# A change to a kernel

A Trainium2 kernel in raw Bass. Each change is traced through the code before it is run; then its result is given, and at the end why.

## The inputs

From the reference program:

~~~python
D_MODEL = 1024
BATCH = 1
SEQ = 512
DEPTH = 1
N_META = 16
BLOCK = 128
N_PAD = BLOCK - N_META
EPS = 1e-6
N_BRANCH = 4
SB_DIM = 64
SB_HEADS = D_MODEL // 128
SB_W = SB_HEADS * SB_DIM
RET_QK = 64
RET_V = 128
RET_HEADS = D_MODEL // 256
RET_QK_W = RET_HEADS * RET_QK
RET_V_W = RET_HEADS * RET_V
RW_DIM = 64
RW_HEADS = D_MODEL // 128
RW_W = RW_HEADS * RW_DIM
RW_W_LORA = 64
RW_A_LORA = 64
RW_V_LORA = 32
RW_G_LORA = 128
RW_IN = 3 * RW_W + RW_W_LORA + RW_A_LORA + RW_G_LORA
RW_LN_EPS = 64e-5
SW_DIM = 64
SW_QH = D_MODEL // 128
SW_KVH = SW_QH // 4
SW_G = SW_QH // SW_KVH
SW_Q_W = SW_QH * SW_DIM
SW_KV_W = SW_KVH * SW_DIM
WINDOW = 128
D_FF = 4 * D_MODEL
IN_SIZES = (SB_W, SB_W, SB_W,
            RET_QK_W, RET_QK_W, RET_V_W, RET_V_W,
            RW_IN,
            SW_Q_W, SW_KV_W, SW_KV_W,
            N_BRANCH * D_MODEL)
N_IN = 3 * SB_W + 2 * RET_QK_W + 2 * RET_V_W + RW_IN + SW_Q_W + 2 * SW_KV_W + N_BRANCH * D_MODEL
def setup_inputs(seed: int = 0) -> dict:
    key = jax.random.key(seed)
    keys = list(jax.random.split(key, 40))
    f32 = jnp.float32
    D = D_MODEL
    def nrm(shape, scale):
        return jax.random.normal(keys.pop(), shape, f32) * scale
    def gain(shape):
        return 1.0 + nrm(shape, 0.05)
    return {
        'x': nrm((BATCH, SEQ, D), 1.0),
        'meta': nrm((N_META, D), 1.0),
        'norm1_g': gain((DEPTH, D)),
        'w_in': nrm((DEPTH, D, N_IN), D ** -0.5),
        'rw_mu': jax.random.uniform(keys.pop(), (DEPTH, RW_IN), f32),
        'rw_w0': jax.random.uniform(keys.pop(), (DEPTH, RW_W), f32, -6.0, -1.0),
        'rw_w2': nrm((DEPTH, RW_W_LORA, RW_W), 0.5 * RW_W_LORA ** -0.5),
        'rw_a0': nrm((DEPTH, RW_W), 0.5),
        'rw_a2': nrm((DEPTH, RW_A_LORA, RW_W), 0.5 * RW_A_LORA ** -0.5),
        'rw_g2': nrm((DEPTH, RW_G_LORA, RW_W), RW_G_LORA ** -0.5),
        'rw_kk': 1.0 + nrm((DEPTH, RW_W), 0.1),
        'rw_ka': 1.0 + nrm((DEPTH, RW_W), 0.1),
        'rw_rk': nrm((DEPTH, RW_HEADS, RW_DIM), 0.1),
        'rw_ln_g': gain((DEPTH, RW_W)),
        'rw_ln_b': nrm((DEPTH, RW_W), 0.02),
        'rw_v0': nrm((DEPTH - 1, RW_W), 0.5),
        'rw_v1': nrm((DEPTH - 1, D, RW_V_LORA), D ** -0.5),
        'rw_v2': nrm((DEPTH - 1, RW_V_LORA, RW_W), 0.5 * RW_V_LORA ** -0.5),
        'sw_qn_g': gain((DEPTH, SW_DIM)),
        'sw_kn_g': gain((DEPTH, SW_DIM)),
        'sw_sink': nrm((DEPTH, SW_QH), 0.5),
        'p_sb': nrm((DEPTH, SB_W, D), SB_W ** -0.5),
        'p_ret': nrm((DEPTH, RET_V_W, D), RET_V_W ** -0.5),
        'p_rw': nrm((DEPTH, RW_W, D), RW_W ** -0.5),
        'p_sw': nrm((DEPTH, SW_Q_W, D), SW_Q_W ** -0.5),
        'w_o': nrm((DEPTH, D, D), D ** -0.5),
        'norm2_g': gain((DEPTH, D)),
        'w_up': nrm((DEPTH, D, D_FF), D ** -0.5),
        'w_down': nrm((DEPTH, D_FF, D), 0.5 * D_FF ** -0.5),
    }
def setup_inputs(seed=0):
    import zlib
    import numpy as np
    out = dict(_drawn_inputs(seed))
    spreads = {}
    factors = {'rw_w2': 8.0,
     'rw_kk': 2.827,
     'rw_ln_g': 4.39,
     'rw_ln_b': 8.0,
     'sw_qn_g': 8.0,
     'sw_kn_g': 8.0,
     'sw_sink': 8.0,
     'norm2_g': 2.855}
    for name, (base, spread) in spreads.items():
        noise = np.random.default_rng([zlib.crc32(name.encode()), seed]).standard_normal(out[name].shape)
        drawn = base * np.exp(spread * noise) if base else spread * noise
        out[name] = __import__('jax').numpy.asarray(drawn.astype(out[name].dtype))
    for name, factor in factors.items():
        out[name] = (out[name] * factor).astype(out[name].dtype)
    return out
~~~

## The kernel

This version passes the check below. Parts that the changes do not touch are left out, as marked.

~~~python
from contextlib import ExitStack
import numpy as np
import concourse.bass as bass
from concourse import mybir
ALU = mybir.AluOpType
ACT = mybir.ActivationFunctionType
AX = mybir.AxisListType
F32 = mybir.dt.float32
F32R = mybir.dt.float32r
P = 128
D = 1024
KD = D // P
T = 512
NB = T // P
N_META = 16
MB = 32
L = MB + T
# ... lines 18 to 21 left out
HD = 64
SBH = 8
RWH = 8
RETH = 4
SWH = 8
CH = 64
# ... lines 28 to 165 left out
def build(nc, x, meta, weights, lora, consts, params, out):
    with ExitStack() as ctx:
        cursor = [SBUF_BASE]
        def place(name, shape, dt=F32, at=None):
            size = 4 * int(np.prod(shape[1:]))
            size = (size + 31) // 32 * 32
            if at is None:
                at = cursor
            t = nc.alloc_sbuf_tensor_at(name, shape, dt, offset=at[0])
            at[0] += size
            assert at[0] <= SBUF_END, (name, at[0])
            return t
# ... lines 178 to 189 left out
        at = [region]
# ... lines 191 to 195 left out
        at = [region]
# ... lines 197 to 199 left out
        KR = place("rw_kappa_r", [P, 4, 2, L], at=at)
# ... lines 201 to 212 left out
        at = [mix_at]
        KT = place("rw_k_tok", [P, T], at=at)
        BT = place("rw_b_tok", [P, T], at=at)
        VT = place("rw_v_tok", [P, T], at=at)
        FK = place("rw_wz", [P, RWH, 2, HD], at=at)
        AM = place("rw_scores", [P, RWH, 4, CH], at=at)
        XX = place("rw_x", [P, RWH, CH], at=at)
# ... lines 220 to 228 stand in the diff
        post = {k: place("rwp_" + k, [P, T], at=at) for k in ("sq", "rs", "bon")}
        top = SBUF_END - 4 * (2 * T + KD * T + KD * T + 2 * 4 * T)
        at = [top]
        gtmp = place("gtmp", [P, 2, T], at=at)
# ... lines 233 to 239 left out
        at = [sb_at]
# ... lines 241 to 250 left out
        at = [top - 4 * (2 * T + 2 * L + T) - 32]
# ... lines 252 to 258 left out
        at = [region]
# ... lines 260 to 270 left out
        at = [region]
        dsc = place("sw_scores", [P, 2, 4, MB + 2 * P], at=at)
        dpm = place("sw_probs_meta", [P, 2, 4, MB], at=at)
        dpt = place("sw_probs_t", [P, 2, 2, T], at=at)
        dpmt = place("sw_probs_meta_t", [P, 2, P], at=at)
        dvmd = place("sw_vmd", [P, 2, 4, HD], at=at)
        dst_ = place("sw_stats", [P, 2, 5, 4], at=at)
        ysw = place("sw_y", [P, 4, T // 2], at=at)
        at = [max(at[0], ret_end)]
        dq = place("sw_q", [P, 4, T], at=at)
        dk = place("sw_k", [P, L], at=at)
        dv = place("sw_v", [P, NB, P], at=at)
# ... lines 283 to 289 left out
        at = [region]
# ... lines 291 to 297 left out
        pst = ctx.enter_context(nc.psum_tensor("pst", [P, 8, 512], F32))
        def scratch(name, shape):
            return nc.dram_tensor("wait_" + name, shape, F32).ap()
        spill = {"rgate": scratch("gate", (P, KD, T)), "bq": scratch("ret_q", (P, 2, T)),
# ... lines 302 to 304 left out
                 "dv": scratch("sw_v", (P, NB, P)), "dvm": scratch("sw_vm", (MB, P))}
        def sem(name):
            return ctx.enter_context(nc.semaphore(name))
# ... lines 308 to 314 left out
        dve_step, act_step, pool_step = sem("dve_step"), sem("act_step"), sem("pool_step")
        rs_ready = sem("rs_ready")
        hn_ready = sem("hn_ready")
        ht_done = sem("ht_done")
# ... lines 319 to 325 stand in the diff
        kkr_ready, kksq_ready, kksum_done, kkclamped, rn_ready = (
            sem("kkr_ready"), sem("kksq_ready"), sem("kksum_done"), sem("kkclamped"), sem("rn_ready"))
        lg_ready, e_ready, rw_elem = sem("lg_ready"), sem("e_ready"), sem("rw_elem")
        tok_done, tok_act, tok_dve = sem("tok_done"), sem("tok_act"), sem("tok_dve")
        am_done, am_ready = sem("am_done"), sem("am_ready")
        m_ready = [sem("m_ready0"), sem("m_ready1")]
        c1_done = [sem("c1_done0"), sem("c1_done1")]
        c1_copied = [sem("c1_copied0"), sem("c1_copied1")]
        tu_done = [sem("tu_done0"), sem("tu_done1")]
# ... lines 335 to 341 stand in the diff
        yf_ready, yh_ready, yl_ready = sem("yf_ready"), sem("yh_ready"), sem("yl_ready")
        merged_ready = sem("merged_ready")
        spill_copied = sem("spill_copied")
        spill_out = [sem("spill_out0"), sem("spill_out1")]
# ... lines 346 to 374 left out
        def C(name, lo=0, hi=None, rows=P):
            a, n = CONST_AT[name]
            return cst[0:rows, a + lo:a + (n if hi is None else hi)]
        def PAR(name, t):
            a, _ = PARAM_AT[name]
            return par[:, a + t:a + t + 1]
        ident = C("ident")
        headsum = C("headsum")
# ... lines 383 to 385 left out
        def four(row):
            return row.rearrange("p (h d) -> p h d", h=4)
# ... lines 388 to 500 left out
        def _(sp):
            for b in range(NB):
                if b == NB - 1:
                    sp.wait_ge(zeros_ready, 1)
# ... lines 505 to 522 left out
        def _(pool):
            nc.gpsimd.memset(xm[:], 0.0).then_inc(zeros_ready, 1)
# ... lines 525 to 554 left out
            def sw_values():
                pool.wait_ge(yl_ready, 12)
                pool.wait_ge(rsz_zeroed, 1)
                nc.gpsimd.memset(dvmd[:], 0.0).then_inc(pool_step, 1)
                pool.wait_ge(pool_step, 2)
                for kv in range(2):
                    for j in range(4):
                        pool.dma_start(dvmd[MB * j:MB * j + MB, kv, j, :], spill["dvm"][:, HD * kv:HD * kv + HD])\
# ... lines 563 to 567 left out
            def pieces(k):
                for _ in range(k):
                    n, part, parts = PIECES[piece[0]]
                    if part == parts - 1:
                        low(UNIT_NO[units_of(JOBS[n])[0]] + W_SLOTS)
                    piece[0] += 1
            def jobs(k):
                n = PIECES[piece[0]][0]
# ... lines 576 to 583 stand in the diff
                step = level0[b] + l
                for g in range(2):
                    if l == 0:
                        pool.wait_ge(am_ready, 4 * b + 2 * g + 2)
                    if step >= 2:
                        pool.wait_ge(x_ready[g], step - 1)
                    nc.gpsimd.tensor_tensor(
                        MM[0:n, step % 2, 4 * g:4 * g + 4, 0:m], AM[0:n, 4 * g:4 * g + 4, 2, 0:m],
                        C("levels", CH * l, CH * l + m, n).unsqueeze(1).broadcast_to([n, 4, m]),
# ... lines 593 to 608 left out
        def _(act):
            steps = [0]
            def link(ins):
                ins.then_inc(act_step, 1)
                steps[0] += 1
                act.wait_ge(act_step, steps[0])
            units = [0]
            def high(upto_unit):
                while units[0] < min(upto_unit, NU):
# ... lines 618 to 621 left out
                    nc.scalar.activation(w_hi[:, u % W_SLOTS, :], raw[:, u % RAW_SLOTS, :], ACT.Copy)\
# ... lines 623 to 628 left out
            for b in list(range(NB - 1)) + [NB, NB - 1]:
                r, src = (P, xt[:, b, :]) if b < NB else (MB, xm[:])
                act.wait_ge(xb_in[b] if b < NB else x_in, 16)
                link(A(sq0[0:r], src, ACT.Square, accum_out=ss0[0:r, b:b + 1]))
                link(A(rs0[0:r, b:b + 1], ss0[0:r, b:b + 1], ACT.Ln, scale=1.0 / D, bias=EPS))
                A(rs0[0:r, b:b + 1], rs0[0:r, b:b + 1], ACT.Exp, scale=-0.5).then_inc(rs_ready, 1)
            act.wait_ge(const_in, 32)
            for k in range(KD):
                act.wait_ge(ht_done, k + 1)
                A(h_hi[:, k, MB:L], pst[:, 2 + k % 4, :], ACT.Copy, scale=PAR("norm1_g", k)).then_inc(hhi_ready, 1)
                A(h_hi[:, k, 0:MB], pst[:, 6 + k % 2, 0:MB], ACT.Copy, scale=PAR("norm1_g", k)).then_inc(hhi_ready, 1)
# ... lines 640 to 643 left out
            act.wait_ge(cbuf_zeroed, 1)
            def c_copy(i):
# ... lines 646 to 649 left out
                A(halves(cbuf[:, i % 3, 1:L + 1]), pair(job_slot(n)), ACT.Copy).then_inc(c_copied, 1)
# ... lines 651 to 691 left out
            def spill_job(n):
# ... lines 693 to 697 left out
                func, scale, rows, to = ACT.Copy, 1.0, P, spill[kind]
                if kind == "bk" or kind == "dk":
                    src, n_ = pair(s), L
                    buf_in = halves(buf)
                    dst = to[:, a, :] if kind == "bk" else to
                else:
                    n_ = T
                    if kind == "rgate":
                        func, scale, dst = ACT.Tanh, 0.5, to[:, b, :]
                    elif kind in ("bv", "dv"):
                        n_ = 2 * P if kind == "bv" else P
                        cols = slice(n_ * a, n_ * a + n_)
                        if b:
                            dst = to[:, b - 1, cols]
                        else:
                            rows, dst = MB, spill[kind + "m"][:, cols]
                    else:
                        dst = to[:, a, :]
# ... lines 716 to 719 left out
                act.dma_start(dst, buf[0:rows, 0:n_]).then_inc(spill_out[i % 2], 16)
# ... lines 721 to 734 left out
            def job(n):
# ... lines 736 to 743 left out
                if kind == "aq":
                    A(sb_q[:, a, :], one, ACT.Copy, scale=float(HD) ** -0.5).then_inc(job_out[kind], 1)
                elif kind == "ak":
                    A(halves(sb_k[:, a, :]), two, ACT.Copy).then_inc(job_out[kind], 1)
                elif kind == "gate":
                    i = kind_no(n)
                    act.wait_ge(job_out["proj"], i + 1)
                    A(gate_t[:, b, :], one, ACT.Copy).then_inc(job_out[kind], 1)
# ... lines 752 to 792 left out
            def sb_end(grp):
                for t in (2 * grp, 2 * grp + 1):
# ... lines 795 to 798 left out
                    A(y_hi[:, t, :], pst[:, 1 + 2 * (t % 2), :], ACT.Copy).then_inc(yh_ready, 1)
# ... lines 800 to 804 left out
            def ret_out(b):
                if b:
                    act.wait_ge(ro_done, b)
                    A(ro[:, :, P * (b - 1):P * b], pst[:, 7 if b % 2 else 1, :].rearrange("p (h i) -> p h i", h=RETH),
                      ACT.Copy).then_inc(ro_ready, 1)
# ... lines 810 to 814 left out
            def ret_norm(h):
# ... lines 816 to 822 left out
                A(y_hi[:, h, :], ro[:, h, :], ACT.Copy).then_inc(yh_ready, 1)
# ... lines 824 to 839 left out
            def sw_keys():
                act.wait_ge(dn_ready, 1)
                act.wait_ge(ro_done, NB)
                for kv in range(2):
                    own, other = slice(HD * kv, HD * kv + HD), slice(HD - HD * kv, P - HD * kv)
                    act.dma_start(dk2[other, kv, :], dk[own, :]).then_inc(dk2_in, 16)
# ... lines 846 to 855 left out
            def sw_turn(i):
                act.wait_ge(dpt_done, i + 1)
                A(dpt[:, i % 2, 0, :], pst[:, 1, :], ACT.Copy).then_inc(dpt_act, 1)
            def sw_out(i):
                b, kv = i // 2, i % 2
                act.wait_ge(do_done, i + 1)
                o = pst[:, 6, P:3 * P].rearrange("p (t q) -> p t q", t=2)
                if i < YSW_STEPS:
                    A(ysw[:, 2 * kv:2 * kv + 2, P * b:P * b + P], o, ACT.Copy).then_inc(ysw_ready, 1)
# ... lines 865 to 868 left out
                A(y_hi[:, 2 * kv:2 * kv + 2, P * b:P * b + P], o, ACT.Copy).then_inc(yh_ready, 1)
                if i == YSW_STEPS:
                    act.wait_ge(ysw_ready, YSW_STEPS)
                    A(y_hi[:, :, 0:P * b], ysw[:], ACT.Copy).then_inc(yh_ready, 1)
# ... lines 873 to 875 left out
            def merge_tile(k):
# ... lines 877 to 879 left out
                A(h_hi[:, k, 0:T], merged[:, k, :], ACT.Copy, scale=0.5).then_inc(m_hi, 1)
            def norm2(b):
# ... lines 882 to 884 left out
                link(A(h2n[:, b, :], x2[:, b, :], ACT.Square, accum_out=ss2[:, 0, b:b + 1]))
                link(A(ss2[:, 1, b:b + 1], ss2[:, 0, b:b + 1], ACT.Ln, scale=1.0 / D, bias=EPS))
                A(ss2[:, 1, b:b + 1], ss2[:, 1, b:b + 1], ACT.Exp, scale=-0.5).then_inc(rs2_ready, 1)
            def norm2_turn(b):
                for k in range(KD):
                    if k % 4 == 0:
                        act.wait_ge(h2t_done, 2 * b + k // 4 + 1)
                    A(h_hi[:, k, P * b:P * b + P], norm2_psum(b, k), ACT.Copy, scale=PAR("norm2_g", k))\
                        .then_inc(h2hi_ready, 1)
            nc.scalar.preload_act_table_set("exp_and_others")
            for b, (n, c0) in enumerate(rw_blocks):
                m = chunks_of(b)[0][2]
                act.wait_ge(tok_done, 4 * b + 1)
                A(FK[0:n, :, 0, :], pst[0:n, 4, :].rearrange("p (h d) -> p h d", h=RWH), ACT.Copy).then_inc(tok_act, 1)
                act.wait_ge(tok_done, 4 * b + 2)
                A(VT[0:n, :], pst[0:n, 5, :], ACT.Copy).then_inc(tok_act, 1)
                fill = RW_FILL[b]
                pieces(fill["score"])
                for l in range(levels_of[b]):
                    for g in range(2 if l else 0):
                        act.wait_ge(c1_done[g], level0[b] + l + 1)
                        A(C1[0:n, 4 * g:4 * g + 4, 0:m], four(pst[0:n, 4 + 2 * g, 0:256])[:, :, 0:m], ACT.Copy)\
                            .then_inc(c1_copied[g], 1)
                    pieces(fill["c1"][l] + fill["tu"][l])
                for g in range(2):
                    act.wait_ge(f_done, 2 * b + g + 1)
                    A(FK[0:n, 4 * g:4 * g + 4, 1, :], four(pst[0:n, 4 + 2 * g, 0:256]), ACT.Copy).then_inc(f_copied, 1)
# ... lines 912 to 927 stand in the diff
            nc.scalar.preload_act_table_set("natural_log_exp_and_others")
            def post_square(t):
                act.wait_ge(postc_ready, t + 1)
                A(post["sq"][:], KR[:, t, 0, MB:L], ACT.Square).then_inc(postq_ready, 1)
            post_square(0)
            for t in range(4):
                act.wait_ge(postv_done, t + 1)
                link(A(post["rs"][:], pst[:, 7 - 4 * (t % 2), :], ACT.Ln, scale=1.0 / HD, bias=RW_LN_EPS))
# ... lines 936 to 940 left out
                A(y_hi[:, t, :], KR[:, t, 0, MB:L], ACT.Copy).then_inc(yh_ready, 1)
# ... lines 942 to 947 left out
        def _(dve):
            steps = [0]
            def link(ins):
                ins.then_inc(dve_step, 1)
                steps[0] += 1
                dve.wait_ge(dve_step, steps[0])
            V = nc.vector
            for i, b in enumerate(list(range(NB - 1)) + [NB, NB - 1]):
# ... lines 956 to 959 left out
            a, _ = PARAM_AT["rw_w0"]
            V.tensor_scalar(half_wa[:], par[:, a:a + 8], 0.5, None, ALU.mult).then_inc(par_ready, 1)
            a, _ = PARAM_AT["rw_ka"]
            V.tensor_scalar(one_minus_ka[:], par[:, a:a + 4], -1.0, 1.0, ALU.mult, ALU.add).then_inc(par_ready, 1)
# ... lines 964 to 973 left out
            V.memset(cbuf[:, :, 0:1], 0.0).then_inc(cbuf_zeroed, 1)
            def c_mix(i, dst):
                dve.wait_ge(c_copied, i + 1)
                cur = cbuf[:, i % 3, 1:L + 1]
                link(V.tensor_tensor(cdif[:], cbuf[:, i % 3, 0:L], cur, ALU.subtract))
                V.scalar_tensor_tensor(out=dst, in0=cdif[:], scalar=PAR("rw_mu", PHASE_C[i][1]), in1=cur,
                                       op0=ALU.mult, op1=ALU.add).then_inc(c_mixed, 1)
# ... lines 981 to 984 left out
            V.tensor_scalar(SG[:], SG[:], 1.0, 0.5, ALU.add, ALU.mult).then_inc(sg_ready, 1)
            for t in range(4):
                LAM, AA, LG, LGX, KKR, T1, SQ, RN, BB, E1, E2, E3 = (tt[k][:] for k in tmp_names)
                kt, rt = KH[:, t, :], KR[:, t, 1, :]
# ... lines 989 to 1026 left out
            def job(n):
# ... lines 1028 to 1039 left out
                elif kind == "proj":
# ... lines 1041 to 1044 left out
                    if a == br_order[0]:
                        V.scalar_tensor_tensor(out=merged[:, b, :], in0=gate_t[:, b, :], scalar=1.0, in1=one,
                                               op0=ALU.add, op1=ALU.mult).then_inc(job_out[kind], 1)
                    else:
                        V.scalar_tensor_tensor(out=gtmp[:, b % 2, :], in0=gate_t[:, b, :], scalar=1.0, in1=one,
                                               op0=ALU.add, op1=ALU.mult).then_inc(job_out[kind], 1)
# ... lines 1051 to 1053 left out
                elif kind == "wo":
                    dve.wait_ge(x2_in, 16)
                    dst = x2[:, b, 2 * P * a:2 * P * a + 2 * P]
                    V.tensor_tensor(dst, pst[:, 2 * s, 0:2 * P], dst, ALU.add).then_inc(job_out[kind], 1)
# ... lines 1058 to 1064 left out
                elif kind == "down":
                    c, kk = b
                    if kk == FH // 2 - 1:
                        dve.wait_ge(dense_done, n + 1)
                        for blk in range(NB):
                            dst = x2[:, blk, T * c:T * c + T]
# ... lines 1071 to 1079 left out
            def sb_meta(grp):
                dve.wait_ge(zm_ln, grp + 1)
                V.scalar_tensor_tensor(out=sb_sm[:], in0=pst[:, 7, :], scalar=0.0, in1=sb_em[:], op0=ALU.max,
                                       op1=ALU.add).then_inc(zm_sp, 1)
            def sb_z(h):
# ... lines 1085 to 1087 left out
                V.scalar_tensor_tensor(out=halves(sb_s[:, T:SB_N]), in0=pst[:, 5:7, 0:3 * P], scalar=0.0,
                                       in1=halves(sb_e[h % 2][:, T:SB_N]), op0=ALU.max, op1=ALU.add).then_inc(z_sp, 1)
            def sb_sums(h):
# ... lines 1091 to 1098 left out
                V.tensor_tensor(sb_cs[:, P:T], sb_s[:, P:T], sb_cs[:, c1:c2], ALU.add).then_inc(z_cs, 1)
# ... lines 1100 to 1113 left out
            def ret_scores(b):
# ... lines 1115 to 1119 left out
                if b:
                    dve.wait_ge(rs_done, b)
                    m = C("ret_mask").rearrange("p (h i) -> p h i", h=RETH)
                    for par_ in range(2):
                        V.tensor_tensor(rsc[:, par_:RETH:2, :], pst[:, 5 + par_, 0:2 * P].rearrange("p (h i) -> p h i", h=2),
                                        m[:, par_:RETH:2, :], ALU.mult).then_inc(rsc_ready, 1)
            def ret_out(b):
                if b < NB:
# ... lines 1128 to 1132 left out
                    for h in range(RETH):
                        r = slice(HD * (h % 2), HD * (h % 2) + HD)
                        V.scalar_tensor_tensor(out=rsz[r, h, :], in0=rsz[r, h, :], scalar=RET_CHUNK_DECAY[h],
                                               in1=pst[r, 4, 2 * P + P * (h // 2):3 * P + P * (h // 2)],
                                               op0=ALU.mult, op1=ALU.add).then_inc(rstate, 1)
# ... lines 1138 to 1152 left out
            def sw_keys():
                dve.wait_ge(dn_ready, 1)
                dve.wait_ge(ro_done, NB)
                for kv in range(2):
                    own = slice(HD * kv, HD * kv + HD)
                    V.tensor_copy(dk2[own, kv, :], dk[own, :]).then_inc(dk2_own, 1)
            def sw_scores(i):
                b, kv = i // 2, i % 2
# ... lines 1161 to 1180 left out
                V.tensor_tensor(st[:, 2, :], st[:, 0, :], sink, ALU.add).then_inc(dmx_ready, 1)
# ... lines 1182 to 1191 left out
            def sw_turn(i):
# ... lines 1193 to 1195 left out
                V.tensor_copy(dpmt[:, i % 2, :], pst[:, 7, P:2 * P]).then_inc(dpt_dve, 1)
            def sw_out(i):
                b, kv = i // 2, i % 2
                if i < YSW_STEPS:
                    return
                ts, cols = slice(2 * kv, 2 * kv + 2), slice(P * b, P * b + P)
                dve.wait_ge(yh_ready, y_count(BRANCH_SW) + i - YSW_STEPS + (1 if i == YSW_STEPS else 2))
                V.tensor_tensor(y_lo[:, ts, cols], pst[:, 6, P:3 * P].rearrange("p (t q) -> p t q", t=2),
                                y_hi[:, ts, cols].bitcast(F32), ALU.subtract)\
# ... lines 1205 to 1224 left out
            for b, (n, c0) in enumerate(rw_blocks):
# ... lines 1226 to 1230 left out
                for g in range(2):
                    for par_ in range(2):
                        dve.wait_ge(am_done, 4 * b + 2 * g + par_ + 1)
                        V.tensor_tensor(
                            AM[0:n, 4 * g + par_:4 * g + 4:2, :, 0:m],
                            pst[0:n, 4 + 2 * g + par_, :].rearrange("p (h q c) -> p h q c", h=2, q=4)[:, :, :, 0:m],
                            four(C("rw_mask", rows=n))[:, :, 0:m].unsqueeze(1).broadcast_to([n, 2, 4, m]),
                            ALU.mult).then_inc(am_ready, 1)
                idb = C("ident_chunk", 0, m, n).unsqueeze(1).broadcast_to([n, 4, m])
                for l in range(levels_of[b]):
                    for g in range(2):
                        hs = slice(4 * g, 4 * g + 4)
                        step = level0[b] + l
                        if l == 0:
                            dve.wait_ge(m_ready[g], step + 1)
                            V.tensor_tensor(XX[0:n, hs, 0:m], MM[0:n, step % 2, hs, 0:m], idb, ALU.add)
                            dve.wait_ge(c1_done[g], step + 1)
                            V.tensor_tensor(TT[0:n, hs, 0:m], four(pst[0:n, 4 + 2 * g, 0:256])[:, :, 0:m],
                                            idb, ALU.add).then_inc(x_ready[g], 1)
# ... lines 1250 to 1252 left out
                        if l < levels_of[b] - 1:
                            V.tensor_tensor(TT[0:n, hs, 0:m], TT[0:n, hs, 0:m],
                                            four(pst[0:n, 4 + 2 * g, 256:512])[:, :, 0:m], ALU.add)
                        V.tensor_tensor(XX[0:n, hs, 0:m], XX[0:n, hs, 0:m],
                                        four(pst[0:n, 5 + 2 * g, 0:256])[:, :, 0:m], ALU.add).then_inc(x_ready[g], 1)
                        dve.wait_ge(x_ready[g], step + 1)
                for g in range(2):
                    dve.wait_ge(wz_done, 2 * b + g + 1)
                    V.tensor_copy(FK[0:n, 4 * g:4 * g + 4, :, :],
                                  pst[0:n, 5 + 2 * g, :].rearrange("p (h a d) -> p h a d", h=4, a=2)).then_inc(wz_ready, 1)
                for g in range(2):
                    ts = slice(2 * g, 2 * g + 2)
                    for ci, (_, col, _) in enumerate(chunks_of(b)):
                        c = 2 * b - 1 + ci if b else 0
                        bank = 4 + 2 * g + ci
                        dve.wait_ge(mn_done, 2 + 4 * (b - 1) + 2 * g + ci + 1 if b else g + 1)
# ... lines 1269 to 1298 stand in the diff
                V.scalar_tensor_tensor(out=KR[:, t, 0, MB:L], in0=pst[:, 4 - 3 * (t % 2), :], scalar=-1.0 / HD,
                                       in1=KR[:, t, 0, MB:L], op0=ALU.mult, op1=ALU.add).then_inc(postc_ready, 1)
            post_center(0)
            for t in range(4):
                y = KR[:, t, 0, MB:L]
# ... lines 1304 to 1308 left out
                link(V.tensor_tensor(y, y, post["rs"][:], ALU.mult))
                link(V.tensor_scalar(y, y, PAR("rw_ln_g", t), PAR("rw_ln_b", t), ALU.mult, ALU.add))
                link(V.tensor_tensor(y, y, post["bon"][:], ALU.add))
# ... lines 1312 to 1324 left out
        def _(pe):
# ... lines 1326 to 1328 left out
            def product3(out, terms, first=True, final=True):
                for i, ((lh, ll), (rh, rl)) in enumerate(terms):
# ... lines 1331 to 1340 left out
            def feature_job(job, cols, part=0, parts=1):
# ... lines 1342 to 1344 left out
                for i, (c0, c1) in enumerate(cols):
# ... lines 1346 to 1481 left out
            SB_AT = [(4, 0), (5, 0), (6, 0), (6, 2 * P)]
            def sb_z(h):
# ... lines 1484 to 1486 left out
                for kb in range(NB):
                    bank, c = SB_AT[kb]
# ... lines 1489 to 1491 left out
            def sb_arg(h):
                pe.wait_ge(z_cs, h + 1)
                for kb in range(NB):
                    bank, c = SB_AT[kb]
# ... lines 1496 to 1498 left out
                    if kb < 3:
                        rhs = (sb_s if kb == 2 else sb_cs)[:, SB_COL[kb + 1]:SB_COL[kb + 1] + w - P]
                        last = M(pst[:, bank, c + P:c + w], C("neg_ones"), rhs, start=False, stop=True,
                                 skip_group_check=True)
# ... lines 1503 to 1508 left out
                last = M(pst[:, 7, :], C("carry_meta", o, o + P), sb_cs[:, 0:T], start=False, stop=True,
                         skip_group_check=True)
                if j == 3:
                    last.then_inc(zm_arg, 1)
            def sb_o(h):
# ... lines 1514 to 1520 left out
                bank = 1 + 2 * (t % 2)
# ... lines 1522 to 1574 left out
            def ret_sum(h):
                pe.wait_ge(rsq_ready, h + 1)
                M(pst[:, 4 + h % 2, :], C("neg_ones"), rsq[:, h % 2, :], start=True, stop=True).then_inc(rss_done, 1)
            def sw_sum(i):
# ... lines 1579 to 1582 left out
                else:
                    for hf in range(2):
                        last = M(pst[:, 1 + 2 * hf, 0:HL], headsum, dsq[:, 0, HL * hf:HL * hf + HL],
                                 start=True, stop=True)
                last.then_inc(dss_done, 1)
            def sw_scores(i):
                b, kv = i // 2, i % 2
# ... lines 1590 to 1597 left out
                for j in range(4):
                    h = 4 * kv + j
                    r = slice(HD * (h % 2), HD * (h % 2) + HD)
                    o = 2 * P * (j // 2)
                    M(pst[:, 4 + j % 2, o:o + w], dq[r, h // 2, P * b:P * b + P],
                      dk2[r, kv, MB + P * (b + 1) - w:MB + P * (b + 1)], start=True, stop=True)
                if i >= 2:
                    pe.wait_ge(ysw_ready, i - 1)
                for j in range(4):
                    h = 4 * kv + j
                    r = slice(HD * (h % 2), HD * (h % 2) + HD)
                    last = M(pst[:, 6 + j % 2, MB * (j // 2):MB * (j // 2) + MB], dq[r, h // 2, P * b:P * b + P],
                             dk2[r, kv, 0:MB], start=True, stop=True)
                last.then_inc(ds_done, 1)
            def sw_turn(i):
                b = i // 2
                pe.wait_ge(dp_ready, i + 1)
                own = MB + (P if b else 0)
# ... lines 1616 to 1618 left out
                for j in range(4):
                    p_ = dsc[:, i % 2, j, :]
                    c = slice(P * j, P * j + P)
                    nc.tensor.transpose(pst[:, 1, c], p_[:, own:own + P], ident)
# ... lines 1623 to 1626 left out
            def sw_out(i):
                b, kv = i // 2, i % 2
                pe.wait_ge(dpt_act, i + 1)
                pe.wait_ge(dpt_dve, i + 1)
                if i == 0:
                    pe.wait_ge(sw_in, 48)
                    pe.wait_ge(sw_vmd_ready, 16 * 8)
# ... lines 1634 to 1648 stand in the diff
                pe.wait_ge(h2n_ready, b + 1)
                if b >= 2:
                    pe.wait_ge(h2lo_ready, KD * (b - 1))
                for k in range(KD):
                    last = nc.tensor.transpose(norm2_psum(b, k), h2n[:, b, P * k:P * k + P], ident)
# ... lines 1654 to 1657 left out
            for b, (n, c0) in enumerate(rw_blocks):
                toks = slice(c0, c0 + n)
                chunks = chunks_of(b)
                m = chunks[0][2]
                for q, tile in enumerate((lambda t: KR[:, t, 0, toks], lambda t: RV[:, t, toks],
                                          lambda t: KH[:, t, toks], lambda t: BH[:, t, toks])):
                    if b >= 1:
                        pe.wait_ge(mn_ready, 1 + 4 * (b - 1))
                        pe.wait_ge(q_ready, min(2 * b - 1, NCHUNK - 1))
# ... lines 1667 to 1674 left out
                for g in range(2):
                    for ab, keys in ((0, KH), (1, BH)):
                        for t in (2 * g, 2 * g + 1):
                            for par_ in range(2):
                                r = slice(HD * par_, HD * par_ + HD)
                                o = 256 * (t % 2) + 128 * ab
                                for rows, col, _ in chunks:
                                    last = M(pst[rows, 4 + 2 * g + par_, o:o + 128]
                                             .rearrange("p (a c) -> p a c", a=2)[:, :, 0:m],
                                             keys[r, t, col:col + m], KR[r, t, :, col:col + m], start=True, stop=True)
# ... lines 1685 to 1688 left out
                for l in range(levels_of[b]):
                    step = level0[b] + l
                    for g in range(2):
# ... lines 1692 to 1694 left out
                        for h in range(4 * g, 4 * g + 4):
                            o = CH * (h % 4)
                            for rows, _, _ in chunks:
                                last = M(pst[rows, 4 + 2 * g, o:o + m], MM[rows, step % 2, h, 0:m],
                                         TT[rows, h, 0:m] if l else C("ident_chunk", 0, m)[rows],
# ... lines 1700 to 1702 left out
                    for g in range(2 if l else 0):
                        pe.wait_ge(c1_copied[g], step - b)
                        for h in range(4 * g, 4 * g + 4):
                            o = CH * (h % 4)
                            if l < levels_of[b] - 1:
                                for rows, _, _ in chunks:
                                    M(pst[rows, 4 + 2 * g, 256 + o:256 + o + m], XX[rows, h, 0:m], C1[rows, h, 0:m],
                                      start=True, stop=True)
                        for h in range(4 * g, 4 * g + 4):
                            o = CH * (h % 4)
                            for rows, _, _ in chunks:
                                last = M(pst[rows, 5 + 2 * g, o:o + m], C1[rows, h, 0:m], XX[rows, h, 0:m],
# ... lines 1715 to 1717 left out
                for g in range(2):
                    pe.wait_ge(x_ready[g], level0[b] + levels_of[b])
                    for h in range(4 * g, 4 * g + 4):
                        for rows, _, _ in chunks:
                            last = M(pst[rows, 4 + 2 * g, HD * (h % 4):HD * (h % 4) + HD], AM[rows, h, 0, 0:m],
                                     VT[rows, HD * h:HD * h + HD], start=True, stop=True)
                    last.then_inc(f_done, 1)
                pieces(fill["f"])
                for g in range(2):
                    pe.wait_ge(f_copied, 2 * b + g + 1)
                    for h in range(4 * g, 4 * g + 4):
                        for rows, _, _ in chunks:
                            last = M(pst[rows, 5 + 2 * g, P * (h % 4):P * (h % 4) + P].rearrange("p (a d) -> p a d", a=2),
                                     XX[rows, h, 0:m], FK[rows, h, :, :], start=True, stop=True)
                    last.then_inc(wz_done, 1)
# ... lines 1733 to 1776 stand in the diff
            def post_sum(t):
                M(pst[:, 4 - 3 * (t % 2), :], headsum, KR[:, t, 0, MB:L], start=True, stop=True).then_inc(post_done, 1)
            post_sum(0)
            for t in range(4):
# ... lines 1781 to 1794 left out
def host_layout(inp):
# ... lines 1796 to 1799 left out
    for name, n in PARAMS:
# ... lines 1801 to 1803 left out
        elif name == "sink":
            cols.append(np.broadcast_to(f(inp["sw_sink"])[0][None, :], (P, SWH)))
# ... lines 1806 to 1821 left out
~~~

## The check

Each version is built for the chip and then run in the instruction-level simulator with its race detector on. The run must end, and the outputs must be finite and agree with the reference within bounds. A version can fail by a data race, a semaphore race, a deadlock, NaN or inf, wrong values, a read of memory that it has not written, or a refusal by the build. The simulator fills memory that was never written with NaN and refuses most reads of bytes that still belong to an earlier tile. The race detector takes semaphore waits and drains, with what follows from them, as order. Queue order serves between TensorE's matmuls and transposes, except in the row-tile case below; on another engine it does not order a compute instruction's write after an earlier compute instruction's read, whatever the distance. It also counts as data races, when nothing orders them, two engines on one PSUM bank and 32-partition quadrant, reads included; two matmuls from different row tiles of one tiling mode into one bank and quadrant; and two Pool instructions in which different Q7 cores both read or both write the same 16 partitions, the cores being counted from each operand's start partition. A wait on an engine's compute instruction covers its earlier compute instructions. Most reads of SBUF or PSUM bytes last written under another tensor's name are refused, padding included.

## Change 1, to the kernel above

~~~diff
--- before.py
+++ after.py
@@ -220,9 +220,8 @@
         TT = place("rw_t", [P, RWH, CH], at=at)
         C1 = place("rw_c1", [P, RWH, CH], at=at)
         MM = place("rw_m", [P, 2, RWH, CH], at=at)
-        MD = place("rw_md", [P, 2, 4, P], at=at)
-        QD = place("rw_qd", [P, 2, 4, P], at=at)
-        QQ = place("rw_q", [P, 4, HD], at=at)
+        MD = place("rw_md", [P, 2, 4, HD], at=at)
+        QQ = place("rw_q", [P, 2, 4, HD], at=at)
         NG = place("rw_ng", [P, 2, 4, HD], at=at)
         stage = place("stage", [P, 2, L], at=at)
         at = [mix_at]
@@ -319,7 +318,7 @@
         hhi_ready = sem("hhi_ready")
         hlo_ready = sem("hlo_ready")
         par_ready = sem("par_ready")
-        zeros_ready, cbuf_zeroed, diag_zeroed = sem("zeros_ready"), sem("cbuf_zeroed"), sem("diag_zeroed")
+        zeros_ready, cbuf_zeroed = sem("zeros_ready"), sem("cbuf_zeroed")
         c_copied, c_mixed = sem("c_copied"), sem("c_mixed")
         wa_tanh, sg_tanh, sg_ready = sem("wa_tanh"), sem("sg_tanh"), sem("sg_ready")
         lora_done, lora_act = sem("lora_done"), sem("lora_act")
@@ -335,7 +334,7 @@
         x_ready = [sem("x_ready0"), sem("x_ready1")]
         f_done, f_copied, wz_done, wz_ready = sem("f_done"), sem("f_copied"), sem("wz_done"), sem("wz_ready")
         mn_done, mn_ready = sem("mn_done"), sem("mn_ready")
-        qn_done, q_ready, qd_ready = sem("qn_done"), sem("q_ready"), sem("qd_ready")
+        qn_done, q_ready, yi_done = sem("qn_done"), sem("q_ready"), sem("yi_done")
         yy_done, yy_copied = sem("yy_done"), sem("yy_copied")
         post_done, postc_ready, postq_ready, postv_done, postr_ready = (
             sem("post_done"), sem("postc_ready"), sem("postq_ready"), sem("postv_done"), sem("postr_ready"))
@@ -576,8 +575,6 @@
                 pieces(FIRST_PIECE.get(n + k, len(PIECES)) - FIRST_PIECE[n])
             low(UNIT_NO[units_of(PHASE_C[-1])[0]] + W_SLOTS)
             pool.wait_ge(rw_elem, 4)
-            nc.gpsimd.memset(MD[:], 0.0).then_inc(diag_zeroed, 1)
-            nc.gpsimd.memset(QD[:], 0.0).then_inc(diag_zeroed, 1)
             pool.wait_ge(table_in, 32)
             def level_mask(b, l):
                 n, m = rw_blocks[b][0], chunks_of(b)[0][2]
@@ -912,16 +909,6 @@
                 pieces(fill["f"] + fill["wz"] + fill["mn"] + fill["end"])
                 if b == 0:
                     continue
-                for ci in range(2):
-                    c = 2 * b - 1 + ci
-                    act.wait_ge(q_ready, c)
-                    if b == 1 and ci == 0:
-                        act.wait_ge(diag_zeroed, 2)
-                    if b >= 2:
-                        act.wait_ge(yy_done, 2 * (b - 1))
-                    for hf in range(2):
-                        r = slice(HD * hf, HD * hf + HD)
-                        A(QD[r, ci, :, HD * hf:HD * hf + HD], QQ[r, :, :], ACT.Copy).then_inc(qd_ready, 1)
                 for ci, (_, col, _) in enumerate(chunks_of(b)):
                     act.wait_ge(yy_done, 2 * (b - 1) + ci + 1)
                     A(KR[:, :, 0, col:col + CH], four(pst[:, 6 + ci, 0:256]), ACT.Copy).then_inc(yy_copied, 1)
@@ -1269,30 +1256,26 @@
                         gcb = GC[:, ts, c:c + 1].broadcast_to([P, 2, HD])
                         nps = pst[:, bank, 256:384].rearrange("p (h d) -> p h d", h=2)
                         if b == 0:
-                            V.tensor_tensor(QQ[:, ts, :], nps, gcb, ALU.mult).then_inc(q_ready if g else mn_ready, 1)
+                            V.tensor_tensor(QQ[:, 1, ts, :], nps, gcb, ALU.mult).then_inc(q_ready if g else mn_ready, 1)
                             continue
                         rr = KR[:, ts, 1, col:col + CH]
                         V.tensor_tensor(rr, rr, pst[:, bank, 0:128].rearrange("p (h d) -> p h d", h=2), ALU.add)
-                        for hf in range(2):
-                            r = slice(HD * hf, HD * hf + HD)
-                            V.tensor_tensor(MD[r, ci, ts, HD * hf:HD * hf + HD],
-                                            pst[r, bank, 128:256].rearrange("p (h d) -> p h d", h=2),
-                                            C("ident_chunk")[r].unsqueeze(1).broadcast_to([HD, 2, HD]), ALU.add)
+                        V.tensor_tensor(MD[:, ci, ts, :], pst[:, bank, 128:256].rearrange("p (h d) -> p h d", h=2),
+                                        C("ident_chunk").unsqueeze(1).broadcast_to([P, 2, HD]), ALU.add)
                         V.tensor_tensor(NG[:, ci, ts, :], nps, gcb, ALU.mult).then_inc(mn_ready, 1)
                 if b == 0:
                     dve.wait_ge(q_ready, 1)
-                    dve.wait_ge(diag_zeroed, 2)
                     continue
                 for ci in range(2):
                     c = 2 * b - 1 + ci
                     if c == NCHUNK - 1:
                         continue
+                    nxt = QQ[:, (c + 1) % 2]
                     dve.wait_ge(qn_done, c)
-                    dve.wait_ge(qd_ready, 2 * c)
                     dve.wait_ge(mn_ready, 1 + 4 * b)
-                    link(V.tensor_tensor(QQ[:], four(pst[:, 4 + ci, 0:256]),
+                    link(V.tensor_tensor(nxt, four(pst[:, 4 + ci, 0:256]),
                                          GC[:, :, c:c + 1].broadcast_to([P, 4, HD]), ALU.mult))
-                    V.tensor_tensor(QQ[:], QQ[:], NG[:, ci], ALU.add).then_inc(q_ready, 1)
+                    V.tensor_tensor(nxt, nxt, NG[:, ci], ALU.add).then_inc(q_ready, 1)
                     dve.wait_ge(q_ready, c + 1)
             def post_center(t):
                 dve.wait_ge(post_done, 3 * t + 1)
@@ -1634,15 +1617,17 @@
                 else:
                     pe.wait_ge(ysw_ready, i)
                 vc = slice(HD * kv, HD * kv + HD)
+                o = [pst[HD * par_:HD * par_ + HD, 6, P:3 * P].rearrange("p (t q) -> p t q", t=2) for par_ in range(2)]
+                def pick(which, par_):
+                    return dpt[:, i % 2, which, :].rearrange("p (t s q) -> p s t q", t=2, s=2)[:, par_]
                 for par_ in range(2):
-                    o = pst[HD * par_:HD * par_ + HD, 6, P:3 * P].rearrange("p (t q) -> p t q", t=2)
-                    def pick(which):
-                        return dpt[:, i % 2, which, :].rearrange("p (t s q) -> p s t q", t=2, s=2)[:, par_]
-                    M(o, dv[:, b, vc], pick(0), start=True, stop=True)
-                    if b:
-                        M(o, dv[:, b - 1, vc], pick(1), start=False, stop=True, skip_group_check=True)
-                    for t in range(2):
-                        last = M(o[:, t], dvmd[:, kv, 2 * t + par_, :], dpmt[:, i % 2, :], start=False, stop=True,
+                    M(o[par_], dv[:, b, vc], pick(0, par_), start=True, stop=True)
+                if b:
+                    for par_ in range(2):
+                        M(o[par_], dv[:, b - 1, vc], pick(1, par_), start=False, stop=True, skip_group_check=True)
+                for t in range(2):
+                    for par_ in range(2):
+                        last = M(o[par_][:, t], dvmd[:, kv, 2 * t + par_, :], dpmt[:, i % 2, :], start=False, stop=True,
                                  skip_group_check=True)
                 last.then_inc(do_done, 1)
             def norm2_turn(b):
@@ -1733,44 +1718,60 @@
                 pieces(fill["wz"])
                 for g in range(2):
                     pe.wait_ge(wz_ready, 2 * b + g + 1)
-                    for ci, (rows, _, _) in enumerate(chunks):
-                        bank = 4 + 2 * g + ci
-                        for h in range(4 * g, 4 * g + 4):
-                            out_rows = slice(HD * (h % 2), HD * (h % 2) + HD)
-                            cc = HD * (h // 2 % 2)
-                            hc = slice(HD * h, HD * h + HD)
-                            if b:
+                    for t in (2 * g, 2 * g + 1):
+                        cc = HD * (t % 2)
+                        quarters = [(4 + 2 * g + ci, rows, slice(HD * par_, HD * par_ + HD), 2 * t + par_,
+                                     slice(HD * (2 * t + par_), HD * (2 * t + par_) + HD))
+                                    for ci, (rows, _, _) in enumerate(chunks) for par_ in range(2)]
+                        if b:
+                            for bank, rows, out_rows, h, hc in quarters:
                                 M(pst[out_rows, bank, cc:cc + CH], FK[rows, h, 0, :], AM[rows, h, 3, :],
                                   start=True, stop=True)
+                            for bank, rows, out_rows, h, hc in quarters:
                                 M(pst[out_rows, bank, 128 + cc:128 + cc + HD], FK[rows, h, 0, :], BT[rows, hc],
                                   start=True, stop=True)
+                        for bank, rows, out_rows, h, hc in quarters:
                             M(pst[out_rows, bank, 256 + cc:256 + cc + HD], KT[rows, hc], VT[rows, hc],
                               start=True, stop=False)
+                        for bank, rows, out_rows, h, hc in quarters:
                             last = M(pst[out_rows, bank, 256 + cc:256 + cc + HD], BT[rows, hc], FK[rows, h, 1, :],
                                      start=False, stop=True)
-                        last.then_inc(mn_done, 1)
+                            if t % 2 and h % 2:
+                                last.then_inc(mn_done, 1)
                     pieces(fill["end" if g else "mn"])
                 if b == 0:
                     continue
                 pe.wait_ge(mn_ready, 1 + 4 * b)
-                for ci, (rows, _, _) in enumerate(chunks):
-                    for h in range(RWH):
-                        dst = pst[HD * (h % 2):HD * (h % 2) + HD, 6 + ci, CH * (h // 2):CH * (h // 2) + CH]
-                        M(dst, VT[rows, HD * h:HD * h + HD], AM[rows, h, 1, :], start=(h < 2), stop=True,
-                          skip_group_check=True)
-                        M(dst, FK[rows, h, 1, :], AM[rows, h, 3, :], start=False, stop=True, skip_group_check=True)
                 for ci, (_, col, _) in enumerate(chunks):
                     c = 2 * b - 1 + ci
                     pe.wait_ge(q_ready, c)
                     if c < NCHUNK - 1:
                         for t in range(4):
-                            last = M(pst[:, 4 + ci, HD * t:HD * t + HD], MD[:, ci, t, :], QQ[:, t, :],
-                                     start=True, stop=True)
+                            for par_ in range(2):
+                                r = slice(HD * par_, HD * par_ + HD)
+                                last = M(pst[r, 4 + ci, HD * t:HD * t + HD], MD[r, ci, t, :], QQ[r, c % 2, t, :],
+                                         start=True, stop=True)
                         last.then_inc(qn_done, 1)
-                    pe.wait_ge(qd_ready, 2 * c)
+                    if ci == 0:
+                        for t in range(4):
+                            for own in range(2):
+                                for cj, (rows, _, _) in enumerate(chunks):
+                                    for par_ in range(2):
+                                        h = 2 * t + par_
+                                        dst = pst[HD * par_:HD * par_ + HD, 6 + cj, CH * t:CH * t + CH]
+                                        if own:
+                                            last = M(dst, FK[rows, h, 1, :], AM[rows, h, 3, :], start=False, stop=True,
+                                                     skip_group_check=True)
+                                        else:
+                                            M(dst, VT[rows, HD * h:HD * h + HD], AM[rows, h, 1, :], start=(t == 0),
+                                              stop=True, skip_group_check=True)
+                        last.then_inc(yi_done, 1)
+                        pe.wait_ge(yi_done, b)
                     for t in range(4):
-                        last = M(pst[:, 6 + ci, CH * t:CH * t + CH], QD[:, ci, t, :], KR[:, t, 1, col:col + CH],
-                                 start=False, stop=True, skip_group_check=True)
+                        for par_ in range(2):
+                            r = slice(HD * par_, HD * par_ + HD)
+                            last = M(pst[r, 6 + ci, CH * t:CH * t + CH], QQ[r, c % 2, t, :], KR[r, t, 1, col:col + CH],
+                                     start=False, stop=True, skip_group_check=True)
                     last.then_inc(yy_done, 1)
             pe.wait_ge(yy_copied, 2 * NB)
             pe.wait_ge(sg_ready, 1)
~~~

### Trace

1. Inventory of the diff.
 - SBUF: `MD` goes from `[P,2,4,P]` to `[P,2,4,HD]`; `QD` is gone; `QQ` gets two slots; `NG` and `stage` move down.
 - Semaphores: `diag_zeroed` and `qd_ready` go, `yi_done` comes.
 - Pool: two memsets are dropped.
 - ACT: the `QD` copies and their waits are dropped.
 - DVE: `QQ[:, 1, ts, :]` at b=0, one `MD` add over 128 partitions, and `nxt` for the state update.
 - PE `sw_out`: reordered, bank 6.
 - PE: the M/N products interleave over chunk and half, banks 4 to 7; `QQ` and `yy` products become 64-row tiles; the chunk-local part moves behind the first `qn_done`, followed by a `yi_done` wait.

2. Space. `MD` was 4096 bytes, `QD` 4096, `QQ` 1024. Now `MD` is 2048 and `QQ` 2048, so `stage` starts 5120 bytes lower and the total shrinks. Could the lowered `stage` meet an earlier occupant? `post` restarts at `mix_at` and takes 3·2048 = 6144 bytes, the extent of `KT`, `BT`, `VT`. `stage` now begins at 28672+6144 = 34816 past `mix_at`, clear of it. Overlays by other placements are in left-out lines; no printed line shows a conflict.

3. Who writes `MD` and `QQ` before reading? The add covers `MD[:, ci, ts, :]` for g=0 and 1, so all four t, 128 partitions and 64 columns. Its source `pst[:, bank, 128:256]` is written for both `out_rows` and both `cc`. No off-diagonal zeros are read any more: the matmul takes `MD[r, ci, t, :]` with K=64. `QQ` slot 1 is filled at b=0 for both g; slot 0 is filled whole by `nxt` at c=1. The memsets are not needed.

4. Arithmetic. The old block-diagonal product gave, for each half, MDᵀ·QQ within that half. The new one is `MD[r]` against `QQ[r]` into `pst[r]`: the same. For y, `QD` held `QQ` blocks diagonally; `QQ[r, c % 2, t, :]` against `KR[r, t, 1, ...]` gives the same sum. `ident_chunk` over all partitions replaces two half reads of the same constant.

5. Slots of `QQ`. c=1 reads slot 1, and DVE writes slot 0. c=2 reads slot 0, DVE writes slot 1. c=7 writes slot 0, and c=8 reads slot 0. Can DVE at c overwrite slot (c+1)%2 while the y product of c-1 still reads it? `dve.wait_ge(qn_done, c)` waits for QN of c, which PE issues after y of c-1. MATMULs complete in program order by the Trainium skill's tensor engine page, and a wait covers earlier instructions. At c=2 that is y of c=1, finished before `qn_done` 2. At c=7, y of c=6. Closed. DVE's second operation follows `link`, and its next write follows `q_ready`.

6. Counts. `mn_done` fires where `t % 2 and h % 2`: at t=2g+1, par_=1, once per chunk. b=0 gives 1 for each g, matching `g + 1`. b=1, g=0 gives 3 and 4; g=1 gives 5 and 6, matching `2 + 4*(b-1) + 2*g + ci + 1`. On the ci=0 increment the two remaining matmuls go to bank 5+2g while DVE reads bank 4+2g, so no bank is shared. b=4 ends at 18. `yi_done` is raised once per b and awaited at b: 1, 2, 3, 4. `qn_done` reaches 7, and the DVE waits stop at 7. `yy_done` still rises twice per block.

7. Row tiles in the M/N products. Chunk ci selects rows 64·ci and bank 4+2g+ci, so each bank sees one row tile. Is an earlier tile still open there? The `wz` products put tile 0 into bank 5+2g, partitions 0-63; tile 1 now writes there, behind `wz_ready`. The `f` products put tile 1 into bank 4+2g, partitions 64-127, ordered through `f_copied`. Both close.

8. Row tiles for QN. Half par_ uses row tile par_ into partitions of half par_, so the two tiles hit different quadrants. Bank 4, partitions 64-127, was last written by tile 0 (M/N, ci=0), and bank 5, partitions 0-63, by tile 1. `pe.wait_ge(mn_ready, 1 + 4 * b)` stands between, via DVE after `mn_done`.

9. Row tiles for y. Chunk-local products put tile 0 in bank 6 and tile 1 in bank 7, the same tiles as the g=1 M/N products. The state product then puts tile 1 in bank 6, partitions 64-127, where tile 0 just wrote. Queue order is insufficient here, but `last.then_inc(yi_done, 1)` and `pe.wait_ge(yi_done, b)` lie between. Bank 7 for ci=1 is covered by the same wait, since both chunks' local parts precede it.

10. Crossing to the next block. Scores put tile par_ into bank 4+2g+par_ on both row halves, and y and QN are now in the same tiling mode. Banks 4 and 5: PE waits `q_ready` at 2b-1, which follows DVE's read of the last QN. Banks 6 and 7: ACT reads y there, and the wait on `yy_copied` that must protect that read is in left-out lines, unchanged. An order of PE writes after ACT's read also orders them after the y products.

11. Written bits. M/N: `KT·VT` opens four groups, each in its own bank and half, and the closing product of each comes before the next t starts there. Y: t=0 starts every bank and half once; t=1..3 use start=False into cleared columns and overwrite; `own` adds, then the state adds. Interleaving across quadrants does not clear a partial sum. `sw_out`: one start per half of bank 6, then only additions, all with K=128, so no row-tile pair arises.

12. Removed waits. ACT lost `q_ready`, `diag_zeroed` and `qd_ready` production; its y copy still waits `yy_done`. DVE lost `qd_ready`, which guarded only against `QD` reads of `QQ`. `AM`, `FK` and `VT` are now read later by PE, yet their next writers wait on `am_done` or `tok_done` of the next block, issued after those reads. Pool keeps `rw_elem` 4 and `am_ready` before `MM`.

13. Hang check. PE at ci=1 waits `q_ready` c, which needs only `qn_done` c-1, issued before the local products. The `yi_done` wait follows its own increment. No cycle appears.

14. Weighing: no printed line yields a fault. The riskiest new access is the state product of tile 1 in bank 6 over tile 0's output, closed by the `yi_done` wait; next is the reuse of `QQ` slots, closed by `qn_done`. What remains is in unseen placements around `stage`. The forecast is a pass.

Verdict before the run: it passes the check (chance of passing: 85 in 100).

### Result

The version passed the check. It also gave the right result on a Trainium2 chip.

## Why change 1 passed

A near version failed with a data race:

~~~text
PsumBankConflict: PSUM bank conflict (core 0): PE WRITE(pst) and the earlier PE WRITE(pst) both use PSUM bank 6, partitions 64-95, and nothing orders them: the earlier instruction is PE instruction #1678 and engine PE is only synchronized with PE instructions through #1616. PSUM collision: two Tensor Engine matmuls from different row tiles (stationary operands at SBUF partitions 0 and 64, tiling mode 64x64) write the same PSUM bank quadrant (partitions 64-127 and 64-127) without ordering. The PE array runs different row tiles of one tiling mode concurrently; on trn2 this is NRT error 1004 (PSUM_COLLISION) at 4 or more fp32 columns per matmul and silently wrong sums at 1-2 columns.
[cut]
~~~

From that version to this one:

~~~diff
--- before.py
+++ after.py
@@ -335,5 +335,5 @@
         f_done, f_copied, wz_done, wz_ready = sem("f_done"), sem("f_copied"), sem("wz_done"), sem("wz_ready")
         mn_done, mn_ready = sem("mn_done"), sem("mn_ready")
-        qn_done, q_ready = sem("qn_done"), sem("q_ready")
+        qn_done, q_ready, yi_done = sem("qn_done"), sem("q_ready"), sem("yi_done")
         yy_done, yy_copied = sem("yy_done"), sem("yy_copied")
         post_done, postc_ready, postq_ready, postv_done, postr_ready = (
@@ -1761,9 +1761,11 @@
                                         dst = pst[HD * par_:HD * par_ + HD, 6 + cj, CH * t:CH * t + CH]
                                         if own:
-                                            M(dst, FK[rows, h, 1, :], AM[rows, h, 3, :], start=False, stop=True,
-                                              skip_group_check=True)
+                                            last = M(dst, FK[rows, h, 1, :], AM[rows, h, 3, :], start=False, stop=True,
+                                                     skip_group_check=True)
                                         else:
                                             M(dst, VT[rows, HD * h:HD * h + HD], AM[rows, h, 1, :], start=(t == 0),
                                               stop=True, skip_group_check=True)
+                        last.then_inc(yi_done, 1)
+                        pe.wait_ge(yi_done, b)
                     for t in range(4):
                         for par_ in range(2):
~~~

The riskiest place is PSUM bank 6, partitions 64-127. The chunk-local products of the first chunk (`FK[rows, h, 1, :]` and `VT[rows, ...]`, rows 0-63) write both halves of bank 6 from row tile 0. The new state product takes `QQ[r, c % 2, t, :]` with `r` = 64-127 and writes the upper half of that bank from row tile 64. Bank 7 is the mirror case at partitions 0-63.

Queue order does not serve between row tiles. The PSUM page of the Trainium skill and the message both state this for tiles of one tiling mode. `last.then_inc(yi_done, 1)` on the last local product, followed by `pe.wait_ge(yi_done, b)`, gives the order, and one wait covers both banks because both chunks' local products precede it.

The near version differs only in `yi_done`. It was refused on bank 6 with stationary operands at partitions 0 and 64 in mode 64x64, PE being synchronized only through #1616 while the earlier write was #1678. The pair is likely a local product and the first upper-half state product.

In the kernel before the change, the state product used `QD[:, ci, t, :]` over all 128 partitions, so it was not a second 64-row tile of the same mode.

The trace in hindsight. The forecast was right, and step 9 decided it: it named tile 0 then tile 1 in bank 6, partitions 64-127, and the `yi_done` wait.

Two statements are too wide. Step 11, "opens four groups": at b=0 there is one chunk, so it is two; four holds for b of 1 and more. Step 13, "needs only `qn_done` c-1": DVE also waits `mn_ready` at 1+4b, which PE has already passed, so no cycle arises.

Step 12's list omits DVE's dropped `diag_zeroed` wait, ACT's dropped `yy_done` wait and PE's dropped `qd_ready` wait; all three served removed buffers or memsets.

The byte sums and semaphore counts recount correctly. Step 10 rested on a left-out `yy_copied` wait and step 2 on unseen placements; the pass settles both doubts for the check.

To carry over. When a full-height matmul is split into 64-row tiles that accumulate onto a bank and quadrant already written from the other row tile in the same tiling mode, look for a wait that covers the earlier tile's last matmul, or an explicit drain, between them, because TensorE queue order does not cover that pair.
